# A change to a kernel

A Trainium2 kernel in raw Bass. Each change is traced through the code before it is run; then its result is given, and at the end why.

## The inputs

From the reference program:

~~~python
D_MODEL = 1024
BATCH = 1
SEQ = 256
DEPTH = 1
POOL_WIDTH = D_MODEL // 2
POOL_WINDOWS = (2, 4, 8, 16)
POOL_GROUPS = len(POOL_WINDOWS)
POOL_GC = POOL_WIDTH // POOL_GROUPS
HEAD_DIM = 64
ATTN_HEADS = (D_MODEL // 2) // HEAD_DIM
ATTN_WIDTH = ATTN_HEADS * HEAD_DIM
MOBA_BLOCK = 256
MOBA_TOPK = 3
QUERY_CHUNK = 64
ROPE_THETA = 500000.0
ROT_DIM = HEAD_DIM // 4
N_BRANCH = 2
IN_WIDTH = 2 * POOL_WIDTH + 4 * ATTN_WIDTH + N_BRANCH * D_MODEL
EPS = 1e-6
DEPTH_2 = 2
CHUNK = 64
Q_BLOCK = 128
N_HEADS_SB = 8
N_HEADS_DIFF = 4
N_HEADS_CHUNK = D_MODEL // HEAD_DIM
D_SB = N_HEADS_SB * HEAD_DIM
D_DIFF = N_HEADS_DIFF * 2 * HEAD_DIM
D_MIX = D_SB + D_DIFF
D_IN_EVEN = 3 * D_SB + 3 * D_DIFF
ROT_DIM_2 = HEAD_DIM // 4
LEFT_CHUNKS = 8
BAND = (LEFT_CHUNKS + 1) * CHUNK
REL_CLIP = 128
N_REL = 2 * REL_CLIP + 1
D_FF_DENSE = 2816
N_EXPERTS = 8
TOP_K = 2
D_FF_EXPERT = 3584
RMS_EPS = 1e-6
N_EVEN = (DEPTH_2 + 1) // 2
N_ODD = DEPTH_2 // 2
F32 = jnp.float32
DEPTH_3 = 2
def setup_inputs(seed=0):
    out = dict(first_inputs(seed))
    for name, value in second_inputs(seed + 1).items():
        if name != "x":
            out[name + "_2"] = value
    for name, value in third_inputs(seed + 2).items():
        if name != "x":
            out[name + "_3"] = value
    return out
def setup_inputs(seed=0):
    import zlib
    import numpy as np
    out = dict(_drawn_inputs(seed))
    spreads = {}
    factors = {'b_ada': 2.69,
     'ev_q_norm_2': 3.016,
     'od_attn_norm_2': 2.671,
     'od_q_norm_2': 3.609,
     'od_k_norm_2': 3.009,
     'nsa_pe_k_3': 64.0,
     'nsa_pe_v_3': 4.875,
     'norm_g_3': 3.029,
     'nsa_w_ck1_3': 4.294,
     'nsa_w_ck2_3': 4.076}
    for name, (base, spread) in spreads.items():
        noise = np.random.default_rng([zlib.crc32(name.encode()), seed]).standard_normal(out[name].shape)
        drawn = base * np.exp(spread * noise) if base else spread * noise
        out[name] = jnp.asarray(drawn.astype(out[name].dtype))
    for name, factor in factors.items():
        out[name] = (out[name] * factor).astype(out[name].dtype)
    return out
~~~

## The kernel

This version passes the check below. Parts that the changes do not touch are left out, as marked.

~~~python
from contextlib import ExitStack
import numpy as np
import concourse.bass as bass
from concourse import mybir
F32 = mybir.dt.float32
F32R = mybir.dt.float32r
BF16 = mybir.dt.bfloat16
I32 = mybir.dt.int32
ALU = mybir.AluOpType
ACT = mybir.ActivationFunctionType
AX = mybir.AxisListType
S = 256
TT = S // 128
D = 1024
KD = D // 128
# ... lines 16 to 25 left out
MOE_CHUNKS = 6 * CF
GATHER_AT = (12, 19, 26, 33)
TILE_MAX = 11
NCMP = 15
CPAD = 32
# ... lines 31 to 83 left out
def build(nc, t):
    ctx = ExitStack()
    with ctx:
        def sb(name, shape, dt=F32):
            return ctx.enter_context(nc.sbuf_tensor(name, shape, dt))
        def sem(name):
            return ctx.enter_context(nc.semaphore(name))
        X = sb("X", [128, TT, D])
        XTH = sb("XTH", [128, KD, S], F32R)
        XTL = sb("XTL", [128, KD, S], F32R)
# ... lines 94 to 98 left out
        O = sb("O", [128, TT, D])
# ... lines 100 to 102 left out
        ident = sb("ident", [128, 128])
# ... lines 104 to 111 left out
        scr = sb("scr", [128, 1920])
# ... lines 113 to 116 left out
        stat = sb("stat", [128, 64])
# ... lines 118 to 120 left out
        lam = sb("lam", [128, 4])
        posi = sb("posi", [128, TT], I32)
        bank = [ctx.enter_context(nc.psum_tensor(f"bank{b}", [128, 512], F32)) for b in range(8)]
        E = [scr[:, 384 * i:384 * i + 384] for i in range(3)]
        E_KEYS, E_COLS = KT[:, 4:6, :].rearrange("p a s -> p (a s)")[:, 0:384], P[:, 0, 512:896]
# ... lines 126 to 191 left out
        c_z4 = [cols(w["fox_w_in_3"], 3088 + 512 * i, 512) for i in range(2)]
# ... lines 193 to 210 left out
        c_z5 = [[half_cols(2608, 0)]]
# ... lines 212 to 229 left out
        consumed = sem("consumed")
# ... lines 231 to 252 left out
# ... lines 253 to 258 stand in the diff
        class Transposes:
            def __init__(self, items, split=False, banks=(4, 5, 6, 7)):
                self.banks = banks
                self.items, self.n, self.split = items, -(-len(items) // 2), split
                self.b, self.ba, self.bd = base["turn"], base["turn_act"], base["turn_dve"]
                self.na = self.n if split else (self.n + 1) // 2
                self.nd = self.n if split else self.n // 2
                base["turn"] += self.n
                base["turn_act"] += self.na
                base["turn_dve"] += self.nd
            def pe(self, pe, ready=lambda i: None, first=0, end=None):
                for i in range(first, self.n if end is None else end):
                    ready(i)
                    if i >= 4 and self.split:
                        pe.wait_ge(turn_dve, self.bd + i - 3)
                    elif i >= 4:
                        pe.wait_ge(turn_dve if i % 2 else turn_act, (self.bd if i % 2 else self.ba) + (i - 4) // 2 + 1)
                    for j, (src, _, _) in enumerate(self.items[2 * i:2 * i + 2]):
                        for tt in range(TT):
                            last = nc.tensor.transpose(self.at(i)[:, j * S + tt * 128:j * S + tt * 128 + 128],
                                                       src(tt), ident[:, :])
                    last.then_inc(turn_ready, 1)
            def act(self, act, first=0, end=None):
                for i in range(first, self.n if end is None else end, 1 if self.split else 2):
                    act.wait_ge(turn_ready, self.b + i + 1)
                    for j, (_, dest, scale) in enumerate(self.items[2 * i:2 * i + 2]):
                        last = nc.scalar.activation(dest[0] if self.split else dest, self.at(i)[:, j * S:j * S + S],
                                                    ACT.Copy, scale=1.0 if scale is None else scale)
                    last.then_inc(turn_act, 1)
# ... lines 288 to 311 left out
        class HeadTransposes:
            def __init__(self, queries, keys):
                self.groups = [(False, *q) for q in queries] + [(True, *k) for k in keys]
                self.n = len(self.groups)
                self.b, self.ba, self.bd = base["turn"], base["turn_act"], base["turn_dve"]
                self.na, self.nd = (self.n + 1) // 2, self.n // 2
                base["turn"] += self.n
                base["turn_act"] += self.na
                base["turn_dve"] += self.nd
            def pe(self, pe, first=0, end=None):
                for i in range(first, self.n if end is None else end):
                    key, srcs, _, _ = self.groups[i]
                    if i >= 4:
                        pe.wait_ge(turn_dve if i % 2 else turn_act, (self.bd if i % 2 else self.ba) + (i - 4) // 2 + 1)
                    for j, src in enumerate(srcs):
                        for tt in range(TT):
                            at_ = j * S + (1 - tt if key else tt) * 128
                            last = nc.tensor.transpose(bank[4 + i % 4][:, at_:at_ + 128], src(tt), ident[:, :])
                    last.then_inc(turn_ready, 1)
            def act(self, act, first=0, end=None):
                for i in range(first, self.n if end is None else end, 2):
                    key, _, dest, how = self.groups[i]
                    src = bank[4 + i % 4][:, :]
                    act.wait_ge(turn_ready, self.b + i + 1)
                    nc.scalar.activation(dest, src, ACT.Copy, scale=how).then_inc(turn_act, 1)
            def dve(self, dve, first=0, end=None):
                for i in range(first + 1, self.n if end is None else end, 2):
                    key, _, dest, how = self.groups[i]
                    src = bank[4 + i % 4][:, :]
                    dve.wait_ge(turn_ready, self.b + i + 1)
                    nc.vector.tensor_scalar(dest, src, how, None, ALU.mult).then_inc(turn_dve, 1)
# ... lines 343 to 348 left out
        def three(out, x, wt, k, start, stop, check=False):
            nc.tensor.matmul(out, x[0], wt[0][:, k, :], start=start, stop=False, skip_group_check=check)
# ... lines 351 to 358 stand in the diff
                steps = [(c, part) for part in range(2) for c in range(by_parts)]
                steps += [(c, part) for c in range(by_parts, len(self.jobs)) for part in range(len(self.jobs[c][0]))]
                for c, part in steps:
                    chunks, width, _, _ = self.jobs[c]
                    if part == 0 and c in beside:
                        beside[c]()
                    if part == 0 and c >= 2:
                        pe.wait_ge(proj_act, self.ba + c - 1)
                    n, k0, nk = chunks[part]
# ... lines 368 to 373 stand in the diff
                    for tt, k in order:
# ... lines 375 to 378 left out
# ... lines 379 to 395 stand in the diff
                for c, (chunks, _, _, _) in enumerate(self.jobs):
                    split_until(dve, beyond(chunks[-1][0], SPLIT - 1))
                    if c in during:
                        during[c]()
                    if c in beside:
                        dve.wait_ge(proj_act, self.ba + c + 1)
                        beside[c]()
            def wait(self, eng):
                eng.wait_ge(proj_act, self.ba + len(self.jobs))
        class OutProduct:
            def __init__(self, chunks, lhs, outs=None, part_ps=None):
                self.chunks, self.lhs = chunks, lhs
                self.outs, self.part_ps = outs or (lambda half, tt: bank[2 * tt + half]), part_ps or out_ps
            def pe(self, pe, first=True, last_=True, operand=None, closes=False, between={}, late=None, other_tokens=None):
                total = self.chunks[-1][1] + self.chunks[-1][2]
                for n, k0, nk in self.chunks:
# ... lines 412 to 415 left out
                    wt = take(pe, n)
# ... lines 417 to 440 left out
            def __init__(self, units, dv, bias, finish, pe_mask=None, bias_ready=None, fourth=E_COLS, spare_ready=None):
                self.spare_ready = spare_ready
                self.units, self.dv, self.bias, self.finish = units, dv, bias, finish
                self.pe_mask, self.bias_ready = pe_mask, bias_ready
                self.E = E + [fourth]
                self.G = 512 // dv
                self.u, self.g = base["unit"], base["group"]
                base["unit"] += len(units)
                base["group"] += len(units) // self.G
# ... lines 450 to 501 left out
            def act(self, act):
                for i in range(len(self.units)):
                    g, uu = i // self.G, i % self.G
                    act.wait_ge(maxed, self.u + i + 1)
                    if uu == 0 and g >= 2:
                        act.wait_ge(grouped, self.g + g - 1)
                    for t0, (a, n) in enumerate(((0, 128), (128, 256))):
                        e = self.E[i % 4][:, a:a + n]
                        last = nc.scalar.activation(e, e, ACT.Exp, bias=nmax[:, i % 4, t0:t0 + 1], scale=-1.0,
                                                    accum_out=rs[:, g % 2, t0, uu:uu + 1])
                    last.then_inc(exped, 1)
# ... lines 513 to 564 left out
        def normed(gain, of=None):
            src = O if of is None else of
            return [(lambda tt, k=k: src[:, tt, k * 128:k * 128 + 128], xt_dest(k), gain and col(gain[0], gain[1] + k))
                    for k in range(KD)]
# ... lines 569 to 574 stand in the diff
        band_in, rel_in = sem("band_in"), sem("rel_in")
        ada_cols, ada_set, xn_set = sem("ada_cols"), sem("ada_set"), sem("xn_set")
        gate_ready, gate_ps, gate_set = sem("gate_ready"), sem("gate_ps"), sem("gate_set")
# ... lines 578 to 584 stand in the diff
        BAND = O_FLAT[:, 0:1536].rearrange("p (g n) -> p g n", g=4)
        GRP = O_FLAT[:, 1536:2048].rearrange("p (g n) -> p g n", g=4)
        C = vec[:, VEC_ROWS["c"][0]:VEC_ROWS["c"][0] + 8]
# ... lines 588 to 634 left out
        def values(c0, n):
# ... lines 636 to 642 stand in the diff
        TD2 = HeadTransposes(query_pairs(1536, 4, 4, -0.125), key_pairs(2048, 4, 4))
        st_z, st_ln, st_sp, st_r, st_w, st_v, st_done = (sem("st_" + x) for x in ("z", "ln", "sp", "r", "w", "v", "done"))
# ... lines 645 to 651 stand in the diff
            link(dve, nc.vector.tensor_scalar(odd, odd, lam[:, 0:1], None, ALU.mult))
# ... lines 653 to 669 left out
        def gate_bank(f, tt):
# ... lines 671 to 677 stand in the diff
        def rel_bias(i, t0):
# ... lines 679 to 682 left out
        A4 = Attention([(*head(h), values(2048 + 64 * h, 64)) for h in range(16)], 64, rel_bias,
# ... lines 684 to 691 stand in the diff
        m_silu, m_mul, m_T, m_Th, m_Tl = (sem("m_" + x) for x in ("silu", "mul", "T", "Th", "Tl"))
# ... lines 693 to 709 left out
        MM = pview(8).rearrange("p (t k) -> p t k", t=2)
# ... lines 711 to 732 left out
        rows = nc.dram_tensor("rows", ((TILE_MAX + 1) * 128, D), F32, kind="Internal").ap()
# ... lines 734 to 739 left out
        T6 = Transposes(normed(("norm3", 0), X), split=True)
        FX = O[:, :, 768:784]
        FA = O[:, :, 784:800]
# ... lines 743 to 749 stand in the diff
        def c_home(h0, j):
# ... lines 751 to 763 left out
        A6 = Attention([(*head(h), values(2048 + 64 * h, 64)) for h in range(16)], 64, c_bias,
# ... lines 765 to 775 stand in the diff
# ... lines 776 to 908 left out
        def square(act, tt, src, col0=0, to=1):
# ... lines 910 to 927 left out
        def add_to_x(dve, seam, last_part, T, before=lambda: None, beside=lambda: None, outs=lambda half, tt: bank[2 * tt + half]):
# ... lines 929 to 1239 left out
        def _(act):
# ... lines 1241 to 1277 left out
            for half_ in range(2):
                nc.scalar.activation(GATE[:, 512 * half_:512 * half_ + 512], bank[half_][:, :], ACT.Copy).then_inc(gate_set, 1)
# ... lines 1280 to 1294 left out
            def tables():
# ... lines 1296 to 1303 stand in the diff
                written[key] = counts["act"]
                ins.then_inc(act_chain, 1)
            def log_weights(heads):
# ... lines 1307 to 1313 left out
                st_write(("exp", heads[-1]), nc.scalar.activation(ST_E[heads[-1]], ST_E[heads[-1]], ACT.Exp, scale=-1.0))
                for i in heads:
# ... lines 1316 to 1322 stand in the diff
            log_weights(LAST_HEADS)
            for i in range(8):
                act.wait_ge(st_r, i + 1)
                nc.scalar.activation(ST_E[i], ST_BANK[i][:, 0:384], ACT.Exp).then_inc(st_w, 1)
# ... lines 1327 to 1364 left out
            nc.scalar.activation(RH, RW[:, :, :], ACT.Copy).then_inc(r_hi, 1)
# ... lines 1366 to 1374 left out
# ... lines 1375 to 1382 stand in the diff
            moe_tiles[act.engine] = tiles
            with act.Fori(0, tiles) as w:
                def hidden_hi(f):
                    act.wait_ge(m_T, w * CF + (f + 1))
                    nc.scalar.activation(MHT[f % 2][0], bank[4 + f % 2][:, :], ACT.Copy).then_inc(m_Th, 1)
                done = SPLIT
                for j, (f0, f1) in enumerate(pairs_):
# ... lines 1390 to 1392 left out
                    act.wait_ge(consumed, w * MOE_CHUNKS + (order_of(N0) + last_gate + 1))
                    if j:
                        act.wait_ge(m_mul, w * CF + f0)
                    for f in range(f0, f1):
                        nc.scalar.activation(MHID[:, f % 2, 0, :], bank[f % 2][:, :], ACT.Silu).then_inc(m_silu, 1)
# ... lines 1398 to 1406 left out
                act.wait_ge(consumed, w * MOE_CHUNKS + (order_of(N0) + MOE_CHUNKS))
                act.wait_ge(y_sent, 16 * w + 16)
                nc.scalar.activation(MY[:, 0:512], bank[6][:, :], ACT.Copy, scale=MG).then_inc(m_ya, 1)
# ... lines 1410 to 1414 left out
            def forget():
                act.wait_ge(f_in, 1)
# ... lines 1417 to 1423 stand in the diff
# ... lines 1424 to 1429 left out
            def block_hi(i, j):
# ... lines 1431 to 1433 left out
                nc.scalar.activation(XBH, block_tiles(i, j), ACT.Copy).then_inc(c_hi, 1)
            def hidden_act(i):
                used(act, c_ck1[2 * i + 1])
                nc.scalar.activation(CH[i], bank[4 + i][:, 0:256], ACT.Silu).then_inc(c_s, 1)
# ... lines 1438 to 1450 stand in the diff
# ... lines 1451 to 1464 left out
            nc.scalar.activation(X[:, 0, :], O[:, 0, :], ACT.Copy, scale=stat[:, 0:1]).then_inc(x_done, 1)
        @block.vector
        def _(dve):
# ... lines 1468 to 1481 left out
            for h in range(2):
# ... lines 1483 to 1494 left out
                for i in range(2 * h, 2 * h + 2):
# ... lines 1496 to 1501 left out
                    nc.vector.tensor_tensor(XTL[:, 2 * i:2 * i + 2, :], XT1[:, i // 2, i % 2 * 2:i % 2 * 2 + 2, :],
                                            XTH[:, 2 * i:2 * i + 2, :].bitcast(F32), ALU.subtract).then_inc(turn_dve, 1)
                if h == 0:
                    split_until(dve, c_in1[1][0][0] + 1)
            dve.wait_ge(gate_bias, 16)
# ... lines 1507 to 1513 stand in the diff
                    last = nc.vector.tensor_copy(scr[:, 256 * g:256 * g + 256],
# ... lines 1515 to 1585 left out
            for tt in range(TT):
                nc.vector.tensor_tensor(O[:, tt, :], X[:, tt, :], GAIN, ALU.mult).then_inc(y_half, 1)
# ... lines 1588 to 1598 left out
            def lambdas():
                dve.wait_ge(lam_in, 16)
                for k in range(2):
# ... lines 1602 to 1613 stand in the diff
            def rotate_heads():
# ... lines 1615 to 1621 stand in the diff
                    nc.vector.scalar_tensor_tensor(out=ST_E[i], in0=ST_BANK[i][:, 0:384], scalar=0.0, in1=ST_E[i],
# ... lines 1623 to 1673 left out
            add_product(dve, 2, DOWN[-1], T4)
# ... lines 1675 to 1681 stand in the diff
            nc.vector.tensor_tensor(RL, RW[:, :, :], RH.bitcast(F32), ALU.subtract).then_inc(r_lo, 1)
# ... lines 1683 to 1685 left out
            nc.vector.memset(stat[:, 60:61], 0.0).then_inc(p_free, 1)
# ... lines 1687 to 1709 left out
            dve.sem_inc(picked, 1)
            link(dve, nc.vector.tensor_scalar(OH1, RANK, 0.5, None, ALU.is_lt))
            dve.wait_ge(pos_ps, 1)
# ... lines 1713 to 1717 left out
            nc.vector.tensor_reduce(MM[:, :, 0], LG, AX.X, ALU.max)
# ... lines 1719 to 1725 stand in the diff
            nc.vector.tensor_reduce(XN_, OVER, AX.X, ALU.add)
# ... lines 1727 to 1738 left out
            nc.vector.tensor_copy(WORK[:, TILE_MAX:TILE_MAX + 1], XN_).then_inc(list_set, 1)
# ... lines 1740 to 1746 stand in the diff
            nc.vector.tensor_tensor(GW, OH1, spread(MM[:, :, 3]), ALU.mult)
            link(dve, nc.vector.tensor_tensor(TMP, OH2, spread(MM[:, :, 2]), ALU.mult))
# ... lines 1749 to 1751 left out
            dve.wait_ge(list_set, 1)
# ... lines 1753 to 1803 left out
            def forget():
                dve.wait_ge(f_ln, 1)
                nc.vector.scalar_tensor_tensor(out=FX, in0=FX, scalar=0.0, in1=FA, op0=ALU.min,
                                               op1=ALU.subtract).then_inc(f_log, 1)
# ... lines 1808 to 1821 left out
            def twice(pairs):
                for tt in range(TT):
                    for src, dest in pairs:
                        last = nc.vector.tensor_copy(dest(tt).rearrange("p (g a d) -> p g a d", g=4, a=2),
                                                     P[:, tt, src:src + 256].rearrange("p (g d) -> p g d", g=4)
                                                     .unsqueeze(2).to_broadcast([128, 4, 2, DH]))
                return last
# ... lines 1829 to 1831 left out
            def blocks(i, groups):
                dve.wait_ge(c_T, i + 1)
                for g in groups:
# ... lines 1835 to 1837 left out
                    for h in range(2):
                        rows = slice(64 * h, 64 * h + 64)
                        for j in range(2):
                            dest = block_tiles(i, j)[rows, :, g * CPAD:g * CPAD + NCMP]
# ... lines 1842 to 1845 left out
                if groups[-1] == 3:
                    dve.wait_ge(c_A, 4 * i + 4)
                    dve.sem_inc(c_full, 1)
            def block_lo(i, j):
# ... lines 1850 to 1856 stand in the diff
                rope(dve, P[:, :, 0:512], cos0, sin0, 8, TT)
# ... lines 1858 to 1864 stand in the diff
                split_until(dve, c_in5[3][1][0] + 1)
                blocks(1, range(2, 4))
            def turned_queries():
# ... lines 1868 to 1870 left out
            def compressed_keys():
                used(dve, c_ck2[0])
                link(dve, nc.vector.tensor_copy(KCN[:, 0, :], bank[6][:, 256:256 + DH]))
# ... lines 1874 to 1880 stand in the diff
# ... lines 1881 to 1884 left out
            def compressed_weights():
# ... lines 1886 to 1909 left out
            def weights_turned():
# ... lines 1911 to 1918 stand in the diff
                ov = O[:, tt, :].rearrange("p (g r d) -> p r g d", g=4, r=4)
# ... lines 1920 to 1941 left out
        def _(pe):
            pe.wait_ge(vec_in, 16)
            pe.wait_ge(const_set, N_CONST)
            nc.tensor.transpose(bank[7][:, 0:NVEC_IN], O[0:NVEC_IN, 1, 0:128],
                                ident[0:NVEC_IN, 0:NVEC_IN]).then_inc(vec_ready, 1)
            def ada_columns(kind, h, out):
                pe.wait_ge(ada_summed, 2 * h + (1 if kind == "scale" else 2))
# ... lines 1949 to 1954 left out
            nc.tensor.transpose(bank[7][:, NVEC_IN:NVEC], LATE, ident[0:NVEC - NVEC_IN, 0:NVEC - NVEC_IN]).then_inc(vec_ready, 1)
# ... lines 1956 to 1959 left out
            def other_columns():
                T1.wait_tiles(pe, 4)
# ... lines 1962 to 1968 stand in the diff
                pe.wait_ge(band_in, 32)
                pe.wait_ge(proj_act, P1.ba + 4)
                TQ1.wait(pe)
                for g in range(4):
                    out = bank[4 + g // 2][:, 256 * (g % 2):256 * (g % 2) + 256]
                    nc.tensor.matmul(out, P[:, 0, g * 128:g * 128 + 128], BAND[:, g, 0:256], start=True, stop=False,
                                     skip_group_check=True)
# ... lines 1976 to 2012 left out
            def stick_scores(heads):
                for i0 in heads[::2]:
# ... lines 2015 to 2017 left out
                    for a in (0, 1):
                        for i in (i0, i0 + 1):
# ... lines 2020 to 2022 left out
                            else:
                                nc.tensor.matmul(z[:, 256:384], k[:, 0:128], q[:, 128:256], start=False, stop=True,
                                                 skip_group_check=True).then_inc(st_z, 1)
# ... lines 2026 to 2033 left out
            for i in range(8):
# ... lines 2035 to 2037 left out
                nc.tensor.matmul(r[:, 128:256], neg_ones[:, :], e[:, 256:384], start=False, stop=True,
                                 skip_group_check=True)
                nc.tensor.matmul(r[:, 256:384], neg_tri[:, :], e[:, 256:384], start=False, stop=True,
                                 skip_group_check=True).then_inc(st_r, 1)
            for j in range(8):
# ... lines 2043 to 2045 left out
                nc.tensor.matmul(bank[0][:, o], p[:, 0:128], v(0), start=True, stop=True, skip_group_check=True)
                nc.tensor.matmul(bank[1][:, o], p[:, 128:256], v(0), start=True, stop=False, skip_group_check=True)
# ... lines 2048 to 2054 stand in the diff
            TO2[0].wait(pe)
# ... lines 2056 to 2062 left out
            def hidden(chunks, outs, n, operand=None):
                for c, k0, nk in chunks:
                    wt = take(pe, c)
# ... lines 2066 to 2075 left out
            for f, (c0, n) in enumerate(ff):
# ... lines 2077 to 2085 left out
                for tt in range(TT):
                    for k in range(n // 128):
                        last = nc.tensor.transpose(bank[5 + 2 * tt][:, k * 128:k * 128 + 128],
                                                   HID[:, f % 2, tt, k * 128:k * 128 + 128], ident[:, :])
                last.then_inc(ffn_T, 1)
            pe.wait_ge(ffn_Tl, NF)
# ... lines 2092 to 2098 stand in the diff
            TO4[0].wait(pe)
# ... lines 2100 to 2189 left out
            late6 = late_tiles(pe, 4, T6)
            def forget_sums():
# ... lines 2192 to 2197 left out
                nc.tensor.matmul(bank[4][0:16, 128:256], FL(1), ident[:, :], start=False, stop=True,
                                 skip_group_check=True).then_inc(f_c, 1)
            def queries6():
                pe.wait_ge(f_cc, 1)
                pe.wait_ge(proj_act, P6.ba + 3)
                TQ6.pe(pe, 0, 4)
# ... lines 2204 to 2210 stand in the diff
            A6.pe(pe, lambda: (pe.wait_ge(g6, 1), TO6[0].pe(pe)))
            TO6[0].wait(pe)
            OUT6[0].pe(pe, last_=False, late=lambda: (pe.wait_ge(g6, 2), TO6[1].pe(pe)))
# ... lines 2214 to 2220 stand in the diff
                        at_n = (n % 2) * S + tt * 128
                        last = nc.tensor.transpose(bank[4 + n // 2][:, at_n:at_n + 128], twice_o(n)(tt), ident[:, :])
                    if n % 4 == 3:
                        last.then_inc(c_T, 1)
            def first_layer_part(i, j):
# ... lines 2226 to 2228 left out
                wt = take(pe, c_ck1[2 * i + j])
# ... lines 2230 to 2232 left out
                last.then_inc(consumed, 1)
# ... lines 2234 to 2239 left out
            def second_layer(i):
                pe.wait_ge(c_hTh, i + 1)
                wt = take(pe, c_ck2[i])
                for k in range(2):
                    for part in wt:
                        last = nc.tensor.matmul(bank[6 + i][:, 256:256 + DH], CHT[i][:, k * 128:k * 128 + 128],
                                                part[:, k, :].bitcast(F32), start=k == 0 and part is wt[0],
# ... lines 2247 to 2253 stand in the diff
            def turn_compressed():
                pe.wait_ge(c_roped, 1)
                nc.tensor.transpose(bank[6][:, 0:128], KCN.rearrange("p a d -> p (a d)"), ident[:, :]).then_inc(c_kT, 1)
            def compressed_scores():
                pe.wait_ge(c_kTc, 1)
                pe.wait_ge(c_s, 2)
                TQ7.wait_queries(pe)
                for tt in range(TT):
                    out = bank[4 + tt][:, :].rearrange("p (q r g c) -> p r g q c", q=2, r=2, g=4)
                    for g in range(4):
                        for r in range(2):
                            last = nc.tensor.matmul(out[:, r, g], QT[:, 2 * g + r, tt * 128:tt * 128 + 128], KCT[:, g, :, :],
                                                    start=True, stop=True, skip_group_check=True)
                    last.then_inc(q_s, 1)
            def turn_weights():
# ... lines 2269 to 2274 left out
            P7.pe(pe, T7, {2: raw_blocks, 3: lambda: first_layer_part(0, 0), (3, 1): lambda: first_layer_part(0, 1),
# ... lines 2276 to 2283 stand in the diff
                pe.wait_ge(proj_act, P7.ba + 7 + tt)
# ... lines 2285 to 2288 left out
            P7.wait(pe)
# ... lines 2290 to 2318 left out
~~~

## The check

Each version is built for the chip and then run in the instruction-level simulator with its race detector on. The run must end, and the outputs must be finite and agree with the reference within bounds. A version can fail by a data race, a semaphore race, a deadlock, NaN or inf, wrong values, a read of memory that it has not written, or a refusal by the build. The simulator fills memory that was never written with NaN and refuses most reads of bytes that still belong to an earlier tile.

## Change 1, to the kernel above

~~~diff
--- before.py
+++ after.py
@@ -253,6 +253,7 @@
         act_chain = sem("act_chain")
         turn_ready, turn_act, turn_dve = sem("turn_ready"), sem("turn_act"), sem("turn_dve")
         proj_act = sem("proj_act")
+        tall_set, tall_turned = sem("tall_set"), sem("tall_turned")
         scored, maxed, exped, turned, copied, valued, grouped = (
             sem(x) for x in ("scored", "maxed", "exped", "turned", "copied", "valued", "grouped"))
         base = {"turn": 0, "turn_act": 0, "turn_dve": 0, "proj_act": 0, "unit": 0, "group": 0}
@@ -351,8 +352,9 @@
             nc.tensor.matmul(out, x[0], wt[1][:, k, :], start=False, stop=False, skip_group_check=check)
             return nc.tensor.matmul(out, x[1], wt[0][:, k, :], start=False, stop=stop, skip_group_check=check)
         class Project:
-            def __init__(self, jobs, lhs, scale=None):
+            def __init__(self, jobs, lhs, scale=None, narrow=None, tall=None):
                 self.jobs, self.lhs, self.scale = jobs, lhs, scale
+                self.narrow, self.tall = narrow, tall
                 self.ba = base["proj_act"]
                 base["proj_act"] += len(jobs)
             def pe(self, pe, operand, beside={}, late=None, by_parts=0):
@@ -368,6 +370,9 @@
                     if (c, part) in beside:
                         beside[c, part]()
                     wt = take(pe, n)
+                    if c == self.narrow:
+                        self.columns(pe, wt)
+                        continue
                     order = [(tt, k) for tt in range(TT) for k in range(nk)]
                     if c == 0:
                         order = [(tt, k) for k in range(nk) for tt in range(TT)]
@@ -379,17 +384,44 @@
                         last = three(bank[(2 * c + tt) % 4][:, 0:width], self.lhs(k0 + k, tt), wt, k,
                                      k0 + k == 0, k0 + k == KD - 1, check=True)
                     last.then_inc(consumed, 1)
+            def columns(self, pe, wt):
+                out = bank[2 * self.narrow % 4][0:self.jobs[self.narrow][1], 0:S]
+                for k in range(KD):
+                    for j, (wk, x) in enumerate(((wt[0], XTH), (wt[1], XTH), (wt[0], XTL))):
+                        last = nc.tensor.matmul(out, wk[:, k, :], x[:, k, :], start=k == 0 and j == 0,
+                                                stop=k == KD - 1 and j == 2, skip_group_check=True)
+                last.then_inc(consumed, 1)
+            def narrow_tokens(self, tt):
+                width = self.jobs[self.narrow][1]
+                return bank[2 * self.narrow % 4 + 1][:, width * tt:width * tt + width]
+            def turn_columns(self, pe, n):
+                width = self.jobs[self.narrow][1]
+                pe.wait_ge(tall_set, n)
+                for tt in range(TT):
+                    last = nc.tensor.transpose(self.narrow_tokens(tt), self.tall[:, tt * 128:tt * 128 + 128],
+                                               ident[0:width, 0:width])
+                last.then_inc(tall_turned, 1)
+            def narrow_act(self, act, n):
+                _, width, dest, func = self.jobs[self.narrow]
+                act.wait_ge(tall_turned, n)
+                for tt in range(TT):
+                    last = nc.scalar.activation(dest(tt), self.narrow_tokens(tt), func,
+                                                scale=stat[:, self.scale + tt:self.scale + tt + 1])
+                last.then_inc(proj_act, 1)
             def act(self, act, beside={}, during={}):
                 for c, (chunks, width, dest, func) in enumerate(self.jobs):
                     split_until(act, beyond(chunks[-1][0], SPLIT - 1))
                     if c in during:
                         during[c]()
                     used(act, chunks[-1][0])
-                    for tt in range(TT):
-                        last = nc.scalar.activation(dest(tt), bank[(2 * c + tt) % 4][:, 0:width], func,
-                                                    scale=stat[:, self.scale + tt:self.scale + tt + 1]
-                                                    if self.scale is not None else 1.0)
-                    last.then_inc(proj_act, 1)
+                    if c == self.narrow:
+                        nc.scalar.activation(self.tall, bank[2 * c % 4][0:width, 0:S], ACT.Copy).then_inc(tall_set, 1)
+                    else:
+                        for tt in range(TT):
+                            last = nc.scalar.activation(dest(tt), bank[(2 * c + tt) % 4][:, 0:width], func,
+                                                        scale=stat[:, self.scale + tt:self.scale + tt + 1]
+                                                        if self.scale is not None else 1.0)
+                        last.then_inc(proj_act, 1)
                     if c in beside:
                         beside[c]()
             def dve(self, dve, beside={}, during={}):
@@ -569,6 +601,7 @@
         xt = lambda kt, tt: (XTH[:, kt, tt * 128:tt * 128 + 128], XTL[:, kt, tt * 128:tt * 128 + 128])
         pcol = lambda c0, n: (lambda tt: P[:, tt, c0:c0 + n])
         ss_ready, ms_ready = sem("ss_ready"), sem("ms_ready")
+        to_exp, exp_made, roped = sem("to_exp"), sem("exp_made"), sem("roped")
         x_ready, squared, x_half, y_half, x_done, o_copied, out_ps = (
             sem("norm_" + x) for x in ("x", "squared", "half", "y_half", "done", "copied", "out_ps"))
         PARTS = ((0, 0), (0, 1), (1, 0), (1, 1))
@@ -578,7 +611,6 @@
         T1 = Transposes([(lambda tt, k=k: XN[:, tt, k * 128:k * 128 + 128], xt_dest(k), None) for k in range(KD)], split=True)
         P1 = Project([(c_in1[i], 512, pcol(in1_order[i], 512), {512: ACT.Silu, 2560: ACT.Silu}.get(in1_order[i], ACT.Copy)
                        if in1_order[i] < 3072 else ACT.Sigmoid) for i in range(10)], xt)
-        roped1 = sem("roped1")
         TQ1 = HeadTransposes(query_pairs(1024, 4, 0, -0.125), key_pairs(1536, 4, 0))
         d_made, d_copied, y_made, y_gated = sem("d_made"), sem("d_copied"), sem("y_made"), sem("y_gated")
         O_FLAT = O[:, :, :].rearrange("p t n -> p (t n)")
@@ -636,7 +668,6 @@
             return lambda kt: P[:, kt, c0:c0 + n]
         A1 = Attention([(*head(h), values(2048 + 64 * h, 64)) for h in range(8)], 64, masked,
                        plain_finish(lambda: A1), bias_ready=mask_number(1), fourth=E_KEYS)
-        roped2 = sem("roped2")
         T2 = Transposes(normed(("g_final", 0), X), split=True)
         P2 = Project([(c_in2[i], 512, pcol(in2_order[i], 512), ACT.Copy) for i in range(6)], xt, scale=2)
         TS2 = HeadTransposes(query_pairs(0, 4, 0, 0.125), key_pairs(512, 4, 0))
@@ -645,7 +676,6 @@
         ST_BANK = [bank[b] for b in (4, 5, 6, 7, 0, 1, 2, 3)]
         FIRST, LAST_HEADS = range(6), range(6, 8)
         ST_E = [scr[:, 384 * i:384 * i + 384] for i in range(5)] + [O[:, 0, 512:896], O[:, 1, 512:896], O[:, 0, 0:384]]
-        lam_dot, lam_exp = sem("lam_dot"), sem("lam_exp")
         cs_ang, cs_set = sem("cs_ang"), sem("cs_set")
         def diff_finish(dve, g):
             odd = rr[:, :, 0:4].rearrange("p t (h m) -> p t h m", m=2)[:, :, :, 1]
@@ -671,7 +701,6 @@
             return bank[4 + 2 * tt] if f else bank[tt]
         def up_bank(f, tt):
             return bank[5 + 2 * tt] if f else bank[2 + tt]
-        roped4 = sem("roped4")
         T4 = Transposes(normed(("od_attn", 0), X), split=True)
         P4 = Project([(c_in3[i], 512, pcol(512 * i, 512), ACT.Copy) for i in range(6)], xt, scale=0)
         TQ4 = HeadTransposes(query_pairs(0, 8, 0, -0.125), key_pairs(1024, 8, 0))
@@ -684,8 +713,8 @@
                        plain_finish(lambda: A4), bias_ready=rel_ready)
         TO4, OUT4 = halves_out(c_out3)
         T5 = Transposes(normed(("od_ffn", 0), X), split=True)
-        lg_ps, lg_exp, lg_exped, picked, pos_ps, cnt_ps, list_set = (sem("moe_" + x) for x in
-                                                                    ("lg", "lgexp", "lgexped", "picked", "pos", "cnt", "list"))
+        lg_ps, picked, pos_ps, cnt_ps, list_set = (sem("moe_" + x) for x in
+                                                                    ("lg", "picked", "pos", "cnt", "list"))
         rw_in, r_hi, r_lo, lg_sum, lg_out = (sem("router_" + x) for x in ("in", "hi", "lo", "sum", "out"))
         RH, RL = (x[:, 0, 0:KD * NEXP].rearrange("p (k e) -> p k e", e=NEXP) for x in (HTH, HTL))
         m_sel, m_selg, m_x, m_xh, m_xl, m_ct, m_ctc = (sem("m_" + x) for x in ("sel", "selg", "x", "xh", "xl", "ct", "ctc"))
@@ -743,7 +772,8 @@
         FC = O[0:16, 0, 512:768]
         P6 = Project([(c_in4[0], 512, pcol(0, 512), ACT.Copy), (c_f, 16, lambda tt: FX[:, tt, :], ACT.Copy)]
                      + [(c_in4[i], 512, pcol(512 * i, 512), ACT.Copy) for i in range(1, 6)]
-                     + [(c_z4[i], 512, pcol(3072 + 512 * i, 512), ACT.Silu) for i in range(2)], xt, scale=0)
+                     + [(c_z4[i], 512, pcol(3072 + 512 * i, 512), ACT.Silu) for i in range(2)], xt, scale=0,
+                     narrow=1, tall=O[0:16, 1, 0:256])
         TQ6 = HeadTransposes(query_pairs(0, 8, 0, -0.125), key_pairs(1024, 8, 0))
         f_in, f_ln, f_log, f_c, f_cc = (sem("f_" + x) for x in ("in", "ln", "log", "c", "cc"))
         c_rows = nc.dram_tensor("c_rows", (16, S), F32, kind="Internal").ap()
@@ -765,11 +795,11 @@
                        plain_finish(lambda: A6), pe_mask=mask_past, bias_ready=c_ready)
         g6 = sem("g6")
         TO6, OUT6 = halves_out(c_out4)
-        roped7 = sem("roped7")
         T7 = Transposes(normed(("norm3", 8), X), split=True)
         P7 = Project([(c_in5[i], 512, pcol(in5_order[i], 512), ACT.Copy) for i in range(5)]
                      + [(c_g5, 48, pcol(2560, 48), ACT.Sigmoid)]
-                     + [(c_z5[i], 512, pcol(3072 + 512 * i, 512), ACT.Silu) for i in range(2)], xt, scale=0)
+                     + [(c_z5[i], 512, pcol(3072 + 512 * i, 512), ACT.Silu) for i in range(2)], xt, scale=0,
+                     narrow=5, tall=scr[0:48, 1664:1920])
         twice_p = lambda n: (lambda tt: P[:, tt, 4096 + 128 * n:4224 + 128 * n])
         twice_o = lambda n: (lambda tt: O[:, tt, 128 * n:128 * n + 128])
         TQ7 = HeadTransposes(query_pairs(0, 8, 0, -0.125),
@@ -1296,8 +1326,8 @@
                 act.wait_ge(cs_ang, 1)
                 link_act(act, nc.scalar.activation(cs2[:, 0, :], cs2[:, 0, :], ACT.Sin))
                 nc.scalar.activation(cs2[:, 1, :], cs2[:, 1, :], ACT.Sin).then_inc(cs_set, 1)
-                act.wait_ge(lam_dot, 1)
-                nc.scalar.activation(lam[:, 2:4], lam[:, 2:4], ACT.Exp).then_inc(lam_exp, 1)
+                act.wait_ge(to_exp, 1)
+                nc.scalar.activation(lam[:, 2:4], lam[:, 2:4], ACT.Exp).then_inc(exp_made, 1)
             written = {}
             def st_write(key, ins):
                 counts["act"] += 1
@@ -1316,7 +1346,7 @@
                     act.wait_ge(act_chain, written["exp", i])
                     nc.scalar.activation(ST_E[i], ST_E[i], ACT.Ln, bias=1.0).then_inc(st_ln, 1)
             def first_logs():
-                act.wait_ge(roped2, 1)
+                act.wait_ge(roped, 2)
                 log_weights(FIRST)
             P2.act(act, {1: tables, 2: lambda: roots(act, stat[:, 16:48]), 4: first_logs},
                    {4: lambda: TS2.act(act)})
@@ -1375,8 +1405,8 @@
             nc.scalar.activation(LGT, bank[0][0:NEXP, 0:S], ACT.Copy).then_inc(lg_out, 1)
             roots(act, stat[:, 0:2])
             moe_hi(act, 0, [2])
-            act.wait_ge(lg_exp, 1)
-            nc.scalar.activation(MM[:, :, 2], MM[:, :, 2], ACT.Exp).then_inc(lg_exped, 1)
+            act.wait_ge(to_exp, 2)
+            nc.scalar.activation(MM[:, :, 2], MM[:, :, 2], ACT.Exp).then_inc(exp_made, 1)
             gathered_hi(act, 0)
             act.wait_ge(list_set, 1)
             tiles = act.value_load(WORK[0:1, TILE_MAX:TILE_MAX + 1], min_val=NEXP, max_val=TILE_MAX)
@@ -1417,7 +1447,8 @@
                 link_act(act, nc.scalar.activation(FA, FX, ACT.Abs))
                 link_act(act, nc.scalar.activation(FA, FA, ACT.Exp, scale=-1.0))
                 nc.scalar.activation(FA, FA, ACT.Ln, bias=1.0).then_inc(f_ln, 1)
-            P6.act(act, {2: forget, 4: lambda: TQ6.act(act, 0, 4), 5: lambda: TQ6.act(act, 4)})
+            P6.act(act, {2: forget, 4: lambda: TQ6.act(act, 0, 4), 5: lambda: TQ6.act(act, 4)},
+                   {2: lambda: P6.narrow_act(act, 1)})
             A6.act(act)
             TO6[0].act(act)
             split_until(act, c_out4[2][0] + 1)
@@ -1438,13 +1469,17 @@
             def hidden_copy(i):
                 act.wait_ge(c_hT, i + 1)
                 nc.scalar.activation(CHT[i], bank[6 + i][:, 0:256], ACT.Copy).then_inc(c_hTh, 1)
+            def gates_act():
+                hidden_copy(1)
+                split_until(act, c_z5[0][1][0] + 1)
+                P7.narrow_act(act, 2)
             def weights_exp():
                 for tt in range(TT):
                     act.wait_ge(q_m, tt + 1)
                     nc.scalar.activation(CS[tt], CS[tt], ACT.Exp).then_inc(q_e, 1)
             P7.act(act, {1: lambda: block_hi(0, 0), 2: lambda: block_hi(0, 1),
                          3: lambda: (TQ7.act(act, 0, 4), block_hi(1, 0)), 4: lambda: hidden_act(1),
-                         5: lambda: hidden_copy(1)},
+                         5: gates_act},
                    {3: lambda: hidden_act(0), 4: lambda: (hidden_copy(0), block_hi(1, 1)), 6: weights_exp})
             TQ7.act(act, 4)
             A7.act(act)
@@ -1507,7 +1542,7 @@
             dve.wait_ge(small_in, 48)
             def keys1():
                 rope(dve, P[:, :, 1536:2048], cos0, sin0, 8, TT)
-                dve.sem_inc(roped1, 1)
+                dve.sem_inc(roped, 1)
             def pooled():
                 dve.wait_ge(d_made, 1)
                 for g in range(4):
@@ -1602,12 +1637,12 @@
                     last = nc.vector.tensor_tensor_reduce(out=scr[:, 64 * k:64 * k + 64], in0=LAMS[:, 128 * k:128 * k + 64],
                                                           in1=LAMS[:, 128 * k + 64:128 * k + 128], scale=1.0,
                                                           scalar=0.0, op0=ALU.mult, op1=ALU.add, accum_out=lam[:, 2 + k:3 + k])
-                last.then_inc(lam_dot, 1)
+                last.then_inc(to_exp, 1)
             def first_sums():
                 dve.wait_ge(x_done, 2)
                 head_sums(dve, 1536)
             def scale_heads():
-                dve.wait_ge(lam_exp, 1)
+                dve.wait_ge(exp_made, 1)
                 link(dve, nc.vector.tensor_tensor(lam[:, 0:1], lam[:, 3:4], lam[:, 2:3], ALU.subtract))
                 link(dve, nc.vector.tensor_scalar(lam[:, 0:1], lam[:, 0:1], -LAM_INIT, None, ALU.add))
                 head_norm(dve, 1536, [(0, 8, "ev_q"), (8, 8, "ev_k")])
@@ -1615,7 +1650,7 @@
                 dve.wait_ge(cs_set, 1)
                 rope(dve, P[:, :, 1536:2048], cos2, sin2, 8, TT)
                 rope(dve, P[:, :, 2048:2560], cos2, sin2, 8, TT)
-                dve.sem_inc(roped2, 1)
+                dve.sem_inc(roped, 1)
             def soft_sums(heads):
                 for i in heads:
                     dve.wait_ge(st_ln, i + 1)
@@ -1675,7 +1710,7 @@
             rms(dve)
             P4.dve(dve, {1: lambda: head_sums(dve, 0), 2: lambda: head_norm(dve, 0, [(0, 16, "od_q")]),
                          3: lambda: head_sums(dve, 1024), 4: lambda: head_norm(dve, 1024, [(0, 16, "od_k")])})
-            dve.sem_inc(roped4, 1)
+            dve.sem_inc(roped, 1)
             P4.wait(dve)
             TQ4.dve(dve)
             dve.wait_ge(r_hi, 1)
@@ -1719,7 +1754,7 @@
             link(dve, nc.vector.scalar_tensor_tensor(out=LG2, in0=OH1, scalar=-BIG, in1=LG, op0=ALU.mult, op1=ALU.add))
             link(dve, nc.vector.tensor_reduce(MM[:, :, 1], LG2, AX.X, ALU.max))
             link(dve, nc.vector.tensor_tensor(MM[:, :, 2], MM[:, :, 1], MM[:, :, 0], ALU.subtract))
-            nc.vector.tensor_tensor(MM[:, :, 2], MM[:, :, 2], stat[:, 0:2], ALU.mult).then_inc(lg_exp, 1)
+            nc.vector.tensor_tensor(MM[:, :, 2], MM[:, :, 2], stat[:, 0:2], ALU.mult).then_inc(to_exp, 1)
             dve.wait_ge(cnt_ps, 1)
             link(dve, nc.vector.tensor_scalar(OVER, bank[4][:, 0:NEXP], 128.5, None, ALU.is_gt))
             link(dve, nc.vector.tensor_tensor(XP, TIES[:, :, 0:NEXP], OVER.unsqueeze(1).to_broadcast([128, NEXP, NEXP]), ALU.mult))
@@ -1740,7 +1775,7 @@
             link(dve, nc.vector.tensor_scalar(KS[:, :, NEXP:TILE_MAX], KS[:, :, NEXP:TILE_MAX], -128.0, None, ALU.add))
             gathered_lo(dve, 0)
             moe_lo(dve, 0, [2])
-            dve.wait_ge(lg_exped, 1)
+            dve.wait_ge(exp_made, 2)
             link(dve, nc.vector.tensor_scalar(MM[:, :, 3], MM[:, :, 2], 1.0, None, ALU.add))
             link(dve, nc.vector.reciprocal(MM[:, :, 3], MM[:, :, 3]))
             link(dve, nc.vector.tensor_tensor(MM[:, :, 2], MM[:, :, 2], MM[:, :, 3], ALU.mult))
@@ -1850,7 +1885,7 @@
                 dve.wait_ge(c_hi, 2 * i + j + 1)
                 nc.vector.tensor_tensor(XBL, block_tiles(i, j), XBH.bitcast(F32), ALU.subtract).then_inc(c_lo, 1)
             def doubled():
-                twice([(1024, lambda tt: O[:, tt, 0:512]), (1280, lambda tt: O[:, tt, 512:1024])]).then_inc(roped7, 1)
+                twice([(1024, lambda tt: O[:, tt, 0:512]), (1280, lambda tt: O[:, tt, 512:1024])]).then_inc(roped, 1)
             def key_blocks():
                 dve.wait_ge(ones_set, 14)
                 blocks(0, range(4))
@@ -1858,7 +1893,7 @@
                 block_lo(0, 0)
             def value_blocks():
                 rope(dve, P[:, :, 512:1024], cos0, sin0, 8, TT)
-                dve.sem_inc(roped7, 1)
+                dve.sem_inc(roped, 1)
                 block_lo(0, 1)
                 split_until(dve, c_ck1[1] + 1)
                 blocks(1, range(0, 2))
@@ -1874,7 +1909,7 @@
                 rope(dve, KCN[:, 0:1, :], con("ccos").unsqueeze(1), con("csin").unsqueeze(1), 1, 1)
                 nc.vector.tensor_copy(KCN[:, 1, :], KCN[:, 0, :]).then_inc(c_roped, 1)
                 keys(2048, 4608)
-                dve.sem_inc(roped7, 1)
+                dve.sem_inc(roped, 1)
             def compressed_turned():
                 dve.wait_ge(c_kT, 1)
                 for a in range(2):
@@ -1911,8 +1946,8 @@
                 for tt in range(TT):
                     dve.wait_ge(q_T, tt + 1)
                     nc.vector.tensor_copy(CPT[tt], bank[6 + tt][:, :]).then_inc(q_Tc, 1)
-            P7.dve(dve, {0: doubled, 1: key_blocks, 2: value_blocks, 3: turned_queries, 4: compressed_keys,
-                         5: compressed_turned}, {4: lambda: block_lo(1, 1), 6: compressed_weights, 7: weights_turned})
+            P7.dve(dve, {0: doubled, 1: key_blocks, 2: value_blocks, 3: turned_queries, 4: compressed_keys},
+                   {4: lambda: block_lo(1, 1), 5: compressed_turned, 6: compressed_weights, 7: weights_turned})
             TQ7.dve(dve, 4)
             for tt in range(TT):
                 dve.wait_ge(q_v, tt + 1)
@@ -1962,7 +1997,7 @@
                 ada_columns("scale", 1, bank[4])
                 ada_columns("shift", 1, bank[5])
             def heads1():
-                pe.wait_ge(roped1, 1)
+                pe.wait_ge(roped, 1)
                 pe.wait_ge(proj_act, P1.ba + 2)
                 TQ1.pe(pe)
             def differences():
@@ -2048,7 +2083,7 @@
                 nc.tensor.matmul(bank[1][:, o], p[:, 256:384], v(1), start=False, stop=True,
                                  skip_group_check=True).then_inc(st_v, 1)
                 if j == 1:
-                    pe.wait_ge(roped2, 1)
+                    pe.wait_ge(roped, 2)
                     TD2.pe(pe)
             TD2.wait(pe)
             A2.pe(pe, lambda: TO2[0].pe(pe))
@@ -2092,7 +2127,7 @@
             DOWN[-1].pe(pe, first=False, closes=True, between=early_tiles(pe, 2, T4))
             P4.pe(pe, T4, late=late_tiles(pe, 2, T4))
             P4.wait(pe)
-            pe.wait_ge(roped4, 1)
+            pe.wait_ge(roped, 3)
             TQ4.pe(pe)
             TQ4.wait(pe)
             A4.pe(pe, lambda: (pe.wait_ge(grouped, A4.g + 1), TO4[0].pe(pe)))
@@ -2204,7 +2239,7 @@
             def keys6():
                 pe.wait_ge(proj_act, P6.ba + 5)
                 TQ6.pe(pe, 4)
-            P6.pe(pe, T6, {4: forget_sums, 5: queries6, 6: keys6}, late6)
+            P6.pe(pe, T6, {(2, 1): lambda: P6.turn_columns(pe, 1), 4: forget_sums, 5: queries6, 6: keys6}, late6)
             P6.wait(pe)
             TQ6.wait(pe)
             pe.wait_ge(const_set, 11)
@@ -2214,7 +2249,7 @@
             OUT6[1].pe(pe, first=False, operand=TO6[1], closes=True, between=early_tiles(pe, 5, T7))
             late7 = late_tiles(pe, 5, T7)
             def raw_blocks():
-                pe.wait_ge(roped7, 1)
+                pe.wait_ge(roped, 4)
                 T7.wait(pe)
                 for n in range(8):
                     for tt in range(TT):
@@ -2247,7 +2282,7 @@
                                                 stop=k == 1 and part is wt[1], skip_group_check=True)
                 last.then_inc(consumed, 1)
             def turn_queries():
-                pe.wait_ge(roped7, 2)
+                pe.wait_ge(roped, 5)
                 pe.wait_ge(c_s, 1)
                 pe.wait_ge(c_full, 2)
                 TQ7.pe(pe, 0, 4)
@@ -2276,8 +2311,8 @@
                            4: turn_queries, (4, 1): lambda: (turn_hidden(0), first_layer_part(1, 0)),
                            5: lambda: (second_layer(0), first_layer_part(1, 1)),
                            6: lambda: (turn_hidden(1), turn_compressed()),
-                           (6, 1): lambda: (compressed_scores(), second_layer(1)), (7, 1): turn_weights}, late7)
-            pe.wait_ge(roped7, 3)
+                           (6, 1): lambda: (P7.turn_columns(pe, 2), compressed_scores(), second_layer(1)), (7, 1): turn_weights}, late7)
+            pe.wait_ge(roped, 6)
             pe.wait_ge(q_Tc, 2)
             TQ7.pe(pe, 4)
             for tt in range(TT):
~~~

### Trace

1. The hunks, in order.
 - New semaphores `tall_set` and `tall_turned`.
 - `Project` gains `narrow` and `tall`. PE calls `columns` for the narrow job and `turn_columns` later. ACT copies PSUM to `tall`, and `narrow_act` finishes the job.
 - `roped1`, `roped2`, `roped4` and `roped7` become one `roped`, waited on at 1 to 6.
 - `lam_dot` and `lg_exp` become `to_exp`. `lam_exp` and `lg_exped` become `exp_made`.
 - P6 has `narrow=1`, `tall=O[0:16, 1, 0:256]`. P7 has `narrow=5`, `tall=scr[0:48, 1664:1920]`.
 - ACT runs `narrow_act` in P6's `during[2]` and in P7's `gates_act`.
 - DVE moves `compressed_turned` from beside 5 to during 5.
 - PE turns the columns at `(2, 1)` in P6 and at `(6, 1)` in P7.

2. Does merging `roped` let an earlier increment satisfy a later wait? The DVE increments come in this order: `keys1` gives 1, `rotate_heads` 2, the line after `P4.dve` 3, `doubled` 4, `value_blocks` 5, `compressed_keys` 6. The waits are PE 1, ACT 2 and PE 2, PE 3, PE 4, 5 and 6. Each old threshold plus the earlier total gives the new one (`roped7` 1, 2, 3 becomes 4, 5, 6). All increments are on DVE's in-order queue. `doubled` attaches its increment to a copy; key blocks and a whole `rope` lie between it and the next `sem_inc`, and `key_blocks` also goes through semaphore waits. The counts agree.

3. `to_exp` is raised by DVE in `lambdas` (1), then by the `MM[:, :, 2]` multiply (2). ACT waits for 1 and later 2, raising `exp_made` to 1 and 2. DVE waits for 1 in `scale_heads` and for 2 before the weights. Each second increment follows a completed handshake of the first. Eight semaphores go and five come, so this change comes no nearer to the semaphore limit.

4. The operands of `columns` in P6: `out = bank[2][0:16, 0:256]`, stationary `wk[:, k, :]` of 128 by 16, moving `x[:, k, :]` of 128 by 256. The output is 1 KiB per partition, inside one 2 KiB bank. There are 24 matmuls; the first has start and the last has stop. The three products are hi·hi, lo·hi and hi·lo, the same terms as `three`. For P7 it is `bank[2][0:48, 0:256]`. Output partitions start at 0, a legal column tile. The loop needs all eight `k` in one chunk; the lines building `c_f` and `c_g5` are left out, though at 16 and 48 columns nothing printed splits them.

5. Are `XTH` and `XTL` complete when `columns` skips the ordinary loop? Job 0 goes over every `k` and both `tt` with both parts through `xt`, and precedes job 1 on PE. P7's narrow job is the sixth. Job 0's waits therefore cover both.

6. The turn in P6: `narrow_tokens` is `bank[3][:, 0:16]` and `[:, 16:32]`. Input is `tall[:, 0:128]`, then `128:256`, at 16 partitions, with `ident[0:16, 0:16]`. This gives 128 tokens by 16, fp32 into PSUM. ACT then applies `stat` per token, the per-partition scale as before. For P7 the slices are `0:48` and `48:96`. The Trainium skill says a transpose clears the bank's bits for small dtypes and never accumulates for them; here nothing is open in bank 3 and the data remain, so the values stand.

7. PSUM reuse in P6. Job 2 uses banks 0 and 1 and PE waits for `ba + 1`, job 0. Bank 2 is read by ACT into `tall` after `used`. The transposes go to bank 3 at `(2, 1)` after `tall_set` 1. Job 3 returns to banks 2 and 3 after `wait_ge(proj_act, self.ba + 2)`. Which increment is that? Job 1 no longer raises it, and `narrow_act` runs in `during[2]` before job 2's copy, so `ba + 2` is the narrow finish. Job 2 then gives `ba + 3`, which `queries6` still reads correctly.

8. Can P6 hang? ACT at job 2 runs `split_until(beyond(..., SPLIT - 1))`, then waits for `tall_turned` 1. PE reaches the turn after job 2 part 0. If a split slot needs part 0 consumed, PE does that before the turn, and its own wait `ba + 1` was met by job 0. `tall_set` 1 was raised in ACT's job 1. If DVE has something beside job 1 (that call is left out) it waits for `ba + 2`, having already split SPLIT - 1 chunks beyond `c_f`. With any lookahead that includes job 2 part 0, so no cycle shows.

9. P7. PE at job 5 waits for `ba + 4`, so job 3 is out of banks 2 and 3. ACT copies to `tall` (`tall_set` 2), then `hidden_copy(1)` waits for `c_hT` 2, produced by `turn_hidden(1)` at the start of job 6. PE's job 6 waits for `ba + 5`, jobs 0 to 4, without the narrow finish. At `(6, 1)` PE waits for `tall_set` 2, already raised, and turns. `narrow_act` raises `ba + 6`. Job 7 needs precisely `ba + 6` before banks 2 and 3. Could the added `split_until(act, c_z5[0][1][0] + 1)` need a chunk after the turn? Even if it needed `c_ck2[1]`, PE goes on through `second_layer(1)` with `c_hTh` 2 raised already and no proj wait. That closes it.

10. DVE in P7. Left beside 5, `compressed_turned` would wait for `ba + 6`, while PE's turn precedes `compressed_scores`, so that might also have ended; moved, it waits only for `c_kT` 1. PE sends that in `turn_compressed` after `c_roped`, raised in DVE's beside 4, and after `turn_hidden(1)`. DVE has split past job 5 before blocking. `compressed_scores` waits for `c_kTc`, which DVE now gives without ACT's narrow finish. No cycle. `c_kT` also orders the bank 6 read after the PE write.

11. Who else touches `tall`? P6's `O[0:16, 1, 0:256]` lies away from `FX` and `FA` (768:800) and `FC` (row 0). T6 reads X, not O; attention output to O comes later. P7's `scr` columns 1664:1920 lie beyond `E` (0:1152). `scr` is 1920 wide, so the slice fits. The rope scratch and the compressed buffers are in left out lines and cannot be ruled on. In P7 `tall` is written before PE reads it, under `tall_set` 2. The stick-breaking heads that used `ST_E[4]` (1536:1920) ended many layers earlier.

12. Forecast. The counters, bank reuse and wait cycles all close. The riskiest new access is the transposes into bank 3 beside an open projection; `pe.wait_ge(proj_act, self.ba + c - 1)` closes it on both sides. Remaining doubt is an unseen user of the `scr` or `O` columns, which would be a data race. A pass is the likelier result.

Verdict before the run: it passes the check (chance of passing: 80 in 100).

### Result

The version passed the check. It also gave the right result on a Trainium2 chip.

## Why change 1 passed

A near version failed with a data race:

~~~text
RaceCondition: Single-core race (core 0)
READ(O) without proper synchronization with prior op WRITE(O) which is Activation instruction #938, but this READ is only synchronized with Activation instructions through #937.
Prior Instruction I-2254 : ACT Activation wait:S[tall_turned]>=1 out=[dt.float32@O_set+768:[[2048, 128], [1, 16]]] in=[dt.float32@bank3_set:[[512, 128], [1, 16]], 0, dt.float32@stat_set:[[64, 128], [1, 1]], 0] func=ActivationFunctionType.Copy 
Current Instruction I-4240 : DVE TensorTensor wait:S[proj_act]>=24 out=[dt.float32@O_set+768:[[2048, 128], [1, 16]]] in=[dt.float32@O_set+768:[[2048, 128], [1, 16]], dt.float32@small_set+384:[[400, 128], [1, 16]]] op=AluOpType.add 
~~~

From that version to this one (the hunks that bear on the fault; 4 others are left out):

~~~diff
--- before.py
+++ after.py
@@ -1448,5 +1448,6 @@
                 link_act(act, nc.scalar.activation(FA, FA, ACT.Exp, scale=-1.0))
                 nc.scalar.activation(FA, FA, ACT.Ln, bias=1.0).then_inc(f_ln, 1)
-            P6.act(act, {2: lambda: (P6.narrow_act(act, 1), forget()), 4: lambda: TQ6.act(act, 0, 4), 5: lambda: TQ6.act(act, 4)})
+            P6.act(act, {2: forget, 4: lambda: TQ6.act(act, 0, 4), 5: lambda: TQ6.act(act, 4)},
+                   {2: lambda: P6.narrow_act(act, 1)})
             A6.act(act)
             TO6[0].act(act)
~~~

The easiest thing to break was the meaning of a `proj_act` count after job 1 of P6 stopped raising it in the ordinary way. P1, P2 and P4 have 10, 6 and 6 jobs, so `P6.ba` is 22. `Project.dve` waits for `self.ba + c + 1`, which for job 1 is 24, before work on FX (`O[:, :, 768:784]`). Job 0 raises 23. In the passing version `narrow_act` is in `during` at key 2, before job 2's own copies, so 24 means that both FX halves are written. Job 2 then raises 25.

The near version called `P6.narrow_act(act, 1)` from the first dictionary, `beside`, which runs after job 2's copies and increment. There 24 was job 2's increment and 25 the narrow one. The message fits: the DVE add waits `S[proj_act]>=24`, reads `O_set+768`, and is synchronized only through Activation #937, while the FX write waiting on `tall_turned` is #938. That #937 is job 2's last copy is likely, since it precedes #938 in ACT order. The lines `{2: forget, ...}` and `{2: lambda: P6.narrow_act(act, 1)}` restore the order. The deciding rule comes from the code: a count names the Nth increment in ACT's order, not a job. The run on the chip was also right.

The trace in hindsight. Step 7 decided it: "`narrow_act` runs in `during[2]` before job 2's copy, so `ba + 2` is the narrow finish". Step 8 named the DVE wait on `ba + 2` that the near version broke, but used it only for deadlock.

Step 12 is false for P6: the quoted proj wait "closes it on both sides". It runs only for `c >= 2`, so at job 1 it does not guard entry to banks 2 and 3; `ba + 2` at job 3 guards the later side.

Steps 4, 8, 9, 10 and 11 rested partly on left-out lines: chunk building, splitting, the DVE call and other users of `scr` and `O`. The pass settles these doubts for the simulator's check, and the chip result was right.

To carry over. When one job of a counted sequence finishes through a separate, later step, place its increment in the engine's order and recheck every wait for `ba + n`, on the other engines too, for which writes that count now covers.
